# A change to a kernel

A Trainium2 kernel in raw Bass. Each change is traced through the code before it is run; then its result is given, and at the end why.

## The inputs

From the reference program:

~~~python
D_MODEL = 1024
BATCH = 1
SEQ = 256
DEPTH = 1
F32 = jnp.float32
RMS_EPS = 1e-6
N_ATTN_HEADS = 8
ATTN_HEAD_DIM = 64
ATTN_W = N_ATTN_HEADS * ATTN_HEAD_DIM
IDX_HEADS = 16
IDX_DIM = 32
IDX_Q = IDX_HEADS * IDX_DIM
TOPK_MAX = 256
Q_BLOCK = 64
N_BUCKETS = 32
MAX_DISTANCE = 128
RWKV_HEADS = 8
RWKV_HEAD = 64
RWKV_W = RWKV_HEADS * RWKV_HEAD
DECAY_LORA = 64
ICLR_LORA = 64
GATE_LORA = 128
RWKV_IN = 3 * RWKV_W + DECAY_LORA + ICLR_LORA + GATE_LORA
GN_EPS = 64e-5
RWKV_START = 3 * ATTN_W + IDX_Q + IDX_DIM + IDX_HEADS
N_IN = RWKV_START + RWKV_IN + 2 * D_MODEL
IN_SPLITS = (ATTN_W, 2 * ATTN_W, 3 * ATTN_W, 3 * ATTN_W + IDX_Q,
             3 * ATTN_W + IDX_Q + IDX_DIM, RWKV_START,
             RWKV_START + RWKV_IN, RWKV_START + RWKV_IN + D_MODEL)
RWKV_SPLITS = (RWKV_W, 2 * RWKV_W, 3 * RWKV_W, 3 * RWKV_W + DECAY_LORA,
               3 * RWKV_W + DECAY_LORA + ICLR_LORA)
N_EXPERTS = 64
N_GROUPS = 8
TOPK_GROUPS = 4
MOE_TOPK = 8
EXPERT_FF = 256
def setup_inputs(seed=0):
    out = dict(first_inputs(seed))
    for name, value in second_inputs(seed + 1).items():
        if name != "x":
            out[name + "_2"] = value
    return out
def setup_inputs(seed=0):
    import zlib
    import numpy as np
    out = dict(_drawn_inputs(seed))
    spreads = {}
    factors = {'k_k': 5.738,
     'k_a': 5.149,
     'lnx_g': 5.054,
     'lnx_b': 5.701,
     'ev_norm_2': 2.919,
     'diff_lq1_2': 8.0,
     'diff_subln_2': 5.138,
     'mla_g_cq_2': 8.0,
     'mla_g_ckv_2': 8.0,
     'od_norm_2': 6.136,
     'xa_norm_2': 8.0,
     'xa_mem_norm_2': 8.0,
     'final_norm_2': 2.819}
    for name, (base, spread) in spreads.items():
        noise = np.random.default_rng([zlib.crc32(name.encode()), seed]).standard_normal(out[name].shape)
        drawn = base * np.exp(spread * noise) if base else spread * noise
        out[name] = jnp.asarray(drawn.astype(out[name].dtype))
    for name, factor in factors.items():
        out[name] = (out[name] * factor).astype(out[name].dtype)
    return out
~~~

## The kernel

This version passes the check below. Parts that the changes do not touch are left out, as marked.

~~~python
import math
from contextlib import ExitStack
import numpy as np
import concourse.bass as bass
from concourse import mybir
F32 = mybir.dt.float32
FR = mybir.dt.float32r
I32 = mybir.dt.int32
ACT = mybir.ActivationFunctionType
ALU = mybir.AluOpType
AX = mybir.AxisListType
P = 128
S = 256
TT = S // P
D = 1024
DC = D // P
DH = 64
QH = 8
# ... lines 19 to 21 left out
C = 64
NC = S // C
NE = 64
FF = 256
EC = FF // P
CAP = 64
FIXED, WIDE, WHOLE, TWINS, UNITS = 4, 4, 28, 16, 46
NOVF = UNITS // 2
NBLK = FIXED + WIDE + WHOLE + TWINS + NOVF
GRP = 8
LEAD = GRP - FIXED
# ... lines 33 to 35 left out
BIG = 1.0e30
TAKEN = -3.0e38
DECAY = math.exp(-0.5)
# ... lines 39 to 44 stand in the diff
_at = 0
for _name, _rows in COLS:
    COL[_name] = _at
# ... lines 48 to 68 left out
BLOCKS = block_order()
# ... lines 70 to 75 left out
def first_rows():
    rows, n = [], 0
    for kind, i in BLOCKS:
# ... lines 79 to 106 left out
    for n, (kind, i) in enumerate(BLOCKS):
        for half in range(2):
# ... lines 109 to 134 left out
class Stage:
    def __init__(self, nc, name):
        self.nc, self.name = nc, name
        self.ctx = ExitStack()
# ... lines 139 to 148 left out
        for sem in self.sems:
# ... lines 150 to 152 left out
    def sbuf(self, name, shape, dtype=F32):
        return self.ctx.enter_context(self.nc.sbuf_tensor(f"{self.name}_{name}", shape, dtype))
    def sem(self, name):
        sem = self.ctx.enter_context(self.nc.semaphore(f"{self.name}_{name}"))
        self.sems.append(sem)
        return sem
    def block(self):
        return self.nc.Block()
class Chain:
    def __init__(self, eng, sem):
        self.eng, self.sem, self.n = eng, sem, 0
    def step(self, ins):
        self.n += 1
        ins.then_inc(self.sem, 1)
        self.eng.wait_ge(self.sem, self.n)
        return ins
class Weights:
    def __init__(self, nc, ctx):
        self.slots = ctx.enter_context(nc.sbuf_tensor("weight_ring", [P, RING, SLOT], F32))
        self.landed = [ctx.enter_context(nc.semaphore(f"weights_landed_{i}")) for i in range(RING)]
        self.filled = ctx.enter_context(nc.semaphore("banks_filled"))
        self.n_filled = 0
        self.done_at = {}
        self.items = []
        self.index = {}
        self.issued = 0
        self.chosen = self.chosen_ready = None
        self.chosen_seen = False
        self.held = self.expert = None
    def plan(self, stage, key, source, chunks, cols):
        self.index[key] = len(self.items)
        self.items.append((stage, source, chunks, cols))
    def view(self, key):
        n = self.index[key]
        _, _, chunks, cols = self.items[n]
# ... lines 188 to 191 left out
    def load(self, sp, n):
        _, source, chunks, cols = self.items[n]
        if n >= RING:
            sp.wait_ge(self.filled, self.done_at[n - RING])
        dst = self.slots[:, n % RING, 0:chunks * cols].rearrange("p (c n) -> p c n", c=chunks)
# ... lines 197 to 208 left out
class Hybrid:
    def __init__(self, nc, dram, out):
        self.nc, self.dram, self.out = nc, dram, out
        self.ctx = ExitStack()
        self.layer, self.scan, self.mixing, self.shifts = ExitStack(), ExitStack(), ExitStack(), ExitStack()
        self.psum = self.ctx.enter_context(nc.psum_tensor("psum", [P, 8, 512], F32))
        self.w = Weights(nc, self.ctx)
        self.fetched = [self.ctx.enter_context(nc.semaphore(f"rows_{i}_fetched")) for i in range(8)]
# ... lines 217 to 220 left out
    def plan_weights(self):
        d, w = self.dram, self.w
        def wide(stage, name, src, rows_by_chunk, c0, ncols, step=None):
            rows = src.shape[0]
            nk = rows // P
            step = step or SLOT // nk
            how = "(c p) n -> p c n" if rows_by_chunk else "(p c) n -> p c n"
            for i in range(0, ncols, step):
                n = min(step, ncols - i)
                w.plan(stage, (name, i // step), src.rearrange(how, p=P)[:, :, c0 + i:c0 + i + n], nk, n)
        z = d["w_in"][0]
        ada = d["ada_w"][0].rearrange("(p c) n -> p c n", p=P)
# ... lines 233 to 243 stand in the diff
        wide("z", "w_v", z, False, W_V, 512)
        wide("z", "w_iq", z, False, W_IQ, 512)
        wide("dsa", "w_ga", z, False, W_GA, D)
# ... lines 247 to 251 left out
        wide("moe", "sh_gate", d["sh_gate"][0], False, 0, FF)
        wide("moe", "sh_up", d["sh_up"][0], False, 0, FF)
        wide("moe", "sh_down", d["sh_down"][0], True, 0, D)
        def expert(s, h, name, how, chunks, cols):
            kind, i = BLOCKS[s]
# ... lines 257 to 284 left out
        for i in range(2):
            stage = f"layer{i}"
# ... lines 287 to 294 left out
    def weight_loads(self, block, name):
# ... lines 296 to 299 left out
        done = set(names[:names.index(name) + 1]) if name in names else self.finished
# ... lines 301 to 313 left out
    def products(self, name, units):
# ... lines 315 to 326 left out
        with Stage(nc, name) as st:
            filled, base = w.filled, w.n_filled
            drained = {"act": st.sem("drained_by_act"), "dve": st.sem("drained_by_dve")}
            steps = {"act": st.sem("act_steps"), "dve": st.sem("dve_steps")}
            n = {"act": 0, "dve": 0}
            done = {}
# ... lines 333 to 345 left out
            def halves(t, item):
                _, _, chunks, cols = w.items[w.index[items[item]]]
# ... lines 348 to 364 left out
            with nc.Block() as block:
# ... lines 366 to 388 left out
                def drains(eng, who):
                    chain = Chain(eng, steps[who])
                    upto = splits(eng, who)
                    if first_split < len(items):
                        for i, (a, b) in enumerate(parts):
                            if who == "act":
                                nc.scalar.activation(oh[:, a:b], operand[:, a:b], ACT.Copy).then_inc(op_high, 1)
# ... lines 396 to 400 left out
                    for i, u in enumerate(units):
                        upto(u["item"] + 1)
                        if u["engine"] == who:
                            eng.wait_ge(filled, base + i + 1)
                            if u["order"] > 1:
                                eng.wait_ge(drained[who], u["order"] - 1)
                            u["drain"](eng, self.psum[:, i % BANKS, :], chain).then_inc(drained[who], 1)
# ... lines 408 to 413 left out
    def start(self):
        nc, d, w, ps = self.nc, self.dram, self.w, self.psum
# ... lines 416 to 418 left out
        self.ident = K("identity", [P, P])
# ... lines 420 to 423 left out
        self.rwT = K("rwkv_out", [P, 4, S], self.mixing)
        self.blockones = K("head_block_ones", [P, P], self.mixing)
# ... lines 426 to 429 left out
        self.levels = K("level_masks", [P, 6, C], self.scan, "right")
        self.pair = K("pair_masks", [P, 2, C], self.scan, "right")
        self.restart = K("chunk_restart", [P, S], self.scan, "right")
# ... lines 433 to 438 stand in the diff
            c1, gain = st.sbuf("c_silu", [P, DC]), st.sbuf("gain", [P, DC])
            stat, sq = st.sbuf("stat", [P, 8]), st.sbuf("square", [P, TT, D])
            diag, factor = st.sbuf("diagonal", [P, TT, P]), st.sbuf("factor", [P, S])
            m4, cols = st.sbuf("modulation_rows", [P, 512]), st.sbuf("modulation_columns", [P, 2, DC])
            (c_landed, ident_landed, x_landed, gain_landed, bias_landed, strict_landed, rows_landed) = (st.sem(x) for x in (
                "c_landed", "identity_landed", "x_landed", "gain_landed", "bias_landed", "strict_landed", "rows_landed"))
            (silu, repeated, x_turned, rows_turned, rows_copied, half_sum, summed, rooted, diag_made, spread, m4_made, cols_turned, cols_made,
             steps, normed, act_done) = (st.sem(x) for x in (
                 "silu_done", "c_repeated", "x_turned", "rows_turned", "rows_copied", "half_summed", "summed", "rooted", "diagonal_made",
                 "factors_spread", "modulation_rows_made", "columns_turned", "columns_made", "dve_steps", "normed", "features_by_act"))
# ... lines 449 to 459 left out
            base = w.n_filled
# ... lines 461 to 463 left out
            with nc.Block() as block:
                self.weight_loads(block, "mod1")
                @block.scalar
                def _(act):
                    act.dma_start(c1[:], d["c"][0].rearrange("(p c) -> p c", p=P)).then_inc(c_landed, 16)
                    act.dma_start(self.ident[:], d["c_ident"]).then_inc(ident_landed, 16)
                    for t in range(TT):
                        act.dma_start(self.x[:, t, :], d["x"][0, t * P:(t + 1) * P, :]).then_inc(x_landed, 16)
                    act.dma_start(self.brow[:], d["ada_b"][0].rearrange("(j n) -> j n", n=512)).then_inc(bias_landed, 16)
# ... lines 473 to 477 left out
                    nc.scalar.activation(sq[:, 1, :], self.x[:, 1, :], ACT.Square, accum_out=stat[:, 1:2]).then_inc(half_sum, 1)
# ... lines 479 to 481 left out
                    nc.scalar.activation(stat[:, 2:4], stat[:, 0:2], ACT.Sqrt).then_inc(rooted, 1)
                    for name, n in COLS:
                        src = d[name]
                        src = src[0] if name != "r_k" else src[0].rearrange("h e -> (h e)")
                        act.dma_start(rows[COL[name]:COL[name] + n, :], src.rearrange("(r p) -> r p", p=P)).then_inc(rows_landed, 16)
# ... lines 487 to 490 left out
                    for c in range(4, DC):
                        nc.scalar.activation(self.hT[:, c, :], self.hT[:, c, :], ACT.Identity, bias=cols[:, 0, c:c + 1],
                                             scale=cols[:, 1, c:c + 1]).then_inc(act_done, 1)
                    act.wait_ge(act_done, 4)
                @block.tensor
                def _(pe):
                    pe.wait_ge(ident_landed, 16)
                    pe.wait_ge(x_landed, 16 * TT)
                    for c in range(DC):
                        for t in range(TT):
                            o = (c % 2) * S + t * P
                            mm = nc.tensor.transpose(ps[:, c // 2, o:o + P], self.x[:, t, bass.DynSlice(c, P, DC)], self.ident[:, :])
# ... lines 503 to 505 left out
                    for k in range(DC):
                        self.matvec(pe, ("mod1", k), 4, k)
                        if k == 4:
                            pe.wait_ge(diag_made, TT)
                            pe.wait_ge(strict_landed, 16)
# ... lines 511 to 523 stand in the diff
                @block.vector
                def _(dve):
                    v, ch = nc.vector, Chain(dve, steps)
                    dve.wait_ge(ident_landed, 16)
                    v.tensor_copy(self.pick[:], self.ident[0:12, 0:12].unsqueeze(2).to_broadcast([12, 12, 32])).then_inc(repeated, 1)
                    dve.wait_ge(silu, 1)
                    v.tensor_copy(self.c32[:], c1[:].unsqueeze(2).to_broadcast([P, DC, 32])).then_inc(repeated, 1)
                    dve.wait_ge(x_landed, 16 * TT)
                    ch.step(v.tensor_tensor_reduce(out=sq[:, 0, :], in0=self.x[:, 0, :], in1=self.x[:, 0, :], scale=1.0, scalar=0.0,
# ... lines 533 to 536 left out
                    self.inverse_root(dve, ch, rooted, 1, stat[:, 0:2], stat[:, 2:4], stat[:, 4:6])
                    for t in range(TT):
                        v.tensor_scalar(diag[:, t, :], self.ident[:], stat[:, 2 + t:3 + t], None, ALU.mult).then_inc(diag_made, 1)
                    dve.wait_ge(spread, 1)
                    ch.step(v.tensor_copy(factor[:], ps[:, 5, 0:S]))
                    dve.wait_ge(x_turned, 1)
                    for b in range(4):
                        v.tensor_tensor(self.hT[:, 2 * b:2 * b + 2, :], ps[:, b, :].rearrange("p (c s) -> p c s", c=2),
                                        factor[:].unsqueeze(1).to_broadcast([P, 2, S]), ALU.mult).then_inc(normed, 1)
                    dve.wait_ge(normed, 4)
                    dve.wait_ge(w.filled, base + DC)
# ... lines 548 to 554 stand in the diff
                    for c in range(4):
                        ch.step(v.tensor_scalar(self.hT[:, c, :], self.hT[:, c, :], cols[:, 1, c:c + 1], cols[:, 0, c:c + 1],
                                                ALU.mult, ALU.add))
                    dve.wait_ge(rows_turned, 1)
                    v.tensor_copy(self.col[:], ps[:, 7, 0:NCOL]).then_inc(rows_copied, 1)
                    dve.wait_ge(rows_copied, 1)
    def matvec(self, pe, key, bank, k):
# ... lines 562 to 575 stand in the diff
        return self.col[p0:p1, at:at + 1]
    def count_unit(self, j, layer=0):
        w = self.w
        w.n_filled += 1
        w.done_at[w.index[(("xa_wkv", layer), j)]] = w.n_filled
        return w.n_filled
    def norm(self, name, x, dst, gain_dram, modulate=None, out_dram=None, tokens=None, normed=None, also=None):
        nc = self.nc
        with Stage(nc, name) as st:
            g = st.sbuf("gain", [P, D])
            y = st.sbuf("normed", [P, TT, D]) if normed is None else normed
            done = tokens if tokens is not None else y
            stat = st.sbuf("stat", [P, 8])
            landed, stored = st.sem("gain_landed"), st.sem("stored")
            half_sum, summed, rooted, ready, turned = (st.sem(s) for s in ("half_summed", "summed", "rooted", "ready", "turned"))
            drained, steps = {"act": st.sem("drained_by_act"), "dve": st.sem("drained_by_dve")}, st.sem("dve_steps")
            with nc.Block() as block:
                self.weight_loads(block, name)
                def drain(eng, who, copy):
                    for b in range(0 if who == "dve" else 1, 4, 2):
                        eng.wait_ge(turned, b + 1)
                        copy(dst[:, 2 * b:2 * b + 2, :],
                             self.psum[:, b, :].rearrange("p (c s) -> p c s", c=2)).then_inc(drained[who], 1)
                    eng.wait_ge(drained[who], 2)
                @block.scalar
                def _(act):
                    act.dma_start(g[:], gain_dram.partition_broadcast(P)).then_inc(landed, 16)
# ... lines 603 to 607 left out
                    nc.scalar.activation(stat[:, 2:4], stat[:, 0:2], ACT.Sqrt).then_inc(rooted, 1)
                    if out_dram is not None:
                        for t in range(TT):
                            act.wait_ge(ready, t + 1)
                            act.dma_start(out_dram[:, t, :], y[:, t, :]).then_inc(stored, 16)
                        act.wait_ge(stored, 16 * TT)
                    if dst is not None:
                        drain(act, "act", lambda out, src: nc.scalar.activation(out, src, ACT.Copy))
# ... lines 616 to 651 left out
    def hold(self, bank, n):
        for _ in range(n):
            self.nc.tensor.matmul(self.psum[:, bank, 0:S], self.ident[:, :], self.strict[:, 0, :], start=True, stop=True)
    def norm_twice(self, loads, early):
        nc, ps, d = self.nc, self.psum, self.dram
        x, dst = self.x, self.hT
        with Stage(nc, "ev_norm") as st:
            g, gc, ge = st.sbuf("gain", [P, D]), st.sbuf("gain_columns", [P, DC]), st.sbuf("even_gain_columns", [P, DC])
            y, sq, stat = st.sbuf("gained", [P, TT, D]), st.sbuf("square", [P, D]), st.sbuf("stat", [P, 16])
# ... lines 661 to 733 left out
    def to_features(self, key, item_chunks, actT, nk, m0, dst, engine, first=True, last=True, func=None, cols=P):
# ... lines 735 to 745 left out
    def to_tokens(self, key, actT, nk, c0, ncols, dst, engine, first=True, last=True):
# ... lines 747 to 771 left out
        for nm, dst in (("w_q", self.qT), ("w_k", self.kT)):
# ... lines 773 to 779 left out
    def rwkv(self):
        nc = self.nc
        with ExitStack() as keep:
            def T(name, shape):
                return keep.enter_context(nc.sbuf_tensor("rw_" + name, shape, F32))
            SC = [P, 4, S]
            gate, bonus, A, R, V, yT = (T(n, SC) for n in ("gate", "bonus", "A", "R", "V", "yT"))
# ... lines 787 to 795 left out
    def rwkv_prepare(self, gate, bonus, A, B, K, R, V, t1, pend):
        nc, col, w, ps = self.nc, self.column, self.w, self.psum
        SC = [P, 4, S]
        N = len(ZR_ORDER)
        with Stage(nc, "rwprep") as st:
# ... lines 801 to 804 left out
            iclr, pp, pprev = bonus, cum, decay
            stay, keep_k = st.sbuf("one_less_mu", [P, 14]), st.sbuf("one_less_k_a", [P, 4])
            (op_high, op_low, high_made, low_made, scaled, shifted, steps, columns_made, inputs_made, lora_filled, norm_filled,
             bonus_filled, decay_made, iclr_made, k_factor_made, squares_made, norms_made, cum_made, before_made, powers_made,
             products_made, rows_copied) = (st.sem(x) for x in (
                 "operand_high_made", "operand_low_made", "weights_high_made", "weights_low_made", "units_scaled", "units_shifted",
                 "dve_steps", "columns_made", "lora_inputs_made", "lora_filled", "norms_filled", "bonus_filled", "decay_made",
# ... lines 812 to 823 stand in the diff
            def halves(buf, t):
                return buf[:, t % 2, :].rearrange("p (c n) -> p c n", c=DC)
            def two(bank):
                return ps[:, bank, :].rearrange("p (c s) -> p c s", c=2)
            def quarter(b0, c):
                return ps[:, b0 + c // 2, (c % 2) * S:(c % 2 + 1) * S]
            with nc.Block() as block:
                self.weight_loads(block, "mod2")
                @block.tensor
                def _(pe):
                    def unit(t):
                        if t >= 3:
                            pe.wait_ge(shifted, t - 2)
                        if t == 0:
                            w.arrived(pe, ("w_zr", ZR_ORDER[0]))
                            wv = w.view(("w_zr", ZR_ORDER[0]))
# ... lines 840 to 846 left out
                        for j in range(2):
                            for k in range(DC):
                                for i, (a, b) in enumerate(ways):
# ... lines 850 to 855 left out
                                                  small[lo:hi, chunk, :], start=True, stop=True)
                        mm.then_inc(lora_filled, 1)
                    def head_sums(b0, sem):
# ... lines 859 to 885 stand in the diff
                    def high(t):
                        w.arrived(act, ("w_zr", ZR_ORDER[t]))
                        if t >= 3:
                            act.wait_ge(w.filled, done[t - 2])
                        a.activation(halves(wh, t), w.view(("w_zr", ZR_ORDER[t])), ACT.Copy).then_inc(high_made, 1)
                    def scale(t):
                        act.wait_ge(w.filled, done[t])
                        for j in range(2):
                            c = 2 * ZR_ORDER[t] + j
                            last = a.activation(dst[ZR_ORDER[t]][:, j, :], ps[:, t % 3, j * S:(j + 1) * S], ACT.Copy,
                                                scale=stay[:, c:c + 1])
                        last.then_inc(scaled, 1)
                    for lo, hi in parts:
                        a.activation(oh[:, lo:hi], self.hT[:, lo:hi], ACT.Copy).then_inc(op_high, 1)
# ... lines 900 to 933 left out
                    for b in range(2):
                        last = a.activation(t1[:, 2 * b:2 * b + 2, :], two(5 + b), ACT.Sqrt)
# ... lines 936 to 940 left out
                    act.wait_ge(before_made, 1)
                    act.wait_ge(powers_made, 1)
                    a.activation(pp[:], cum[:], ACT.Exp, scale=-DECAY).then_inc(powers_made, 1)
# ... lines 944 to 950 stand in the diff
                def _(dve):
                    v, ch = nc.vector, Chain(dve, steps)
                    def low(t):
                        dve.wait_ge(high_made, t)
                        v.tensor_tensor(halves(wl, t), w.view(("w_zr", ZR_ORDER[t])), halves(wh, t).bitcast(F32),
                                        ALU.subtract).then_inc(low_made, 1)
                    def shift(t):
                        dve.wait_ge(scaled, t + 1)
                        for j in range(2):
                            c = 2 * ZR_ORDER[t] + j
# ... lines 961 to 1019 left out
    def rwkv_chunks(self, head, B, K, V, BK, pend, gate, bonus, yT):
        nc = self.nc
        W = QH * DH
        with Stage(nc, "rwchunk") as st:
# ... lines 1024 to 1028 left out
            filled, act_done, steps = st.sem("filled"), st.sem("act_done"), st.sem("dve_steps")
# ... lines 1030 to 1098 left out
            with ExitStack() as scope, nc.Block() as block:
# ... lines 1100 to 1102 left out
                def product(b, a, x, sem):
                    for h in range(QH):
                        for lo in (0, C):
                            rows = slice(lo, lo + C)
# ... lines 1107 to 1109 left out
                def _(pe):
                    for q in range(2):
                        pe.wait_ge(xt_made, q + 1)
                        for h in range(QH):
                            for lo in (0, C):
                                rows = slice(lo, lo + C)
# ... lines 1116 to 1171 left out
            with Stage(nc, "rwseq") as s2:
# ... lines 1173 to 1175 left out
                with nc.Block() as block:
                    self.weight_loads(block, "rwseq")
                    @block.tensor
                    def _(pe):
# ... lines 1180 to 1205 left out
                        for n in range(NC):
# ... lines 1207 to 1214 left out
                            for h in range(QH):
                                mm = nc.tensor.matmul(out(n, 3, h), S_(h), head(3, h, t0, t1_), start=False, stop=False,
                                                      skip_group_check=True)
# ... lines 1218 to 1238 left out
                    def _(dve):
                        v = nc.vector
                        v.memset(state[:], 0.0).then_inc(dve_d, 1)
                        for n in range(NC):
# ... lines 1243 to 1251 left out
                            v.tensor_tensor(sv, sv, pend[:, :, n:n + 1].to_broadcast([P, 4, DH]), ALU.mult).then_inc(dve_d, 1)
                        dve.wait_ge(dve_d, 4 * NC + 1)
                    @block.scalar
                    def _(act):
                        for n in range(NC):
                            act.wait_ge(pe_done, 4 * n + 4)
                            nc.scalar.activation(yT[:, :, n * C:(n + 1) * C], by_head(ps[:, 6 + n % 2, 0:256]),
                                                 ACT.Copy).then_inc(act_d, 1)
                        act.wait_ge(act_d, NC)
        self.scan.close()
# ... lines 1262 to 1342 stand in the diff
        with Stage(nc, name) as st:
            logit = st.sbuf("logits", [P, 2, ns * TT, S])
            prob = st.sbuf("probs", [P, 2, ns * TT, S])
            pT = st.sbuf("probs_T", [P, 2, TT, S])
            nmax, rsum, rinv = (st.sbuf(x, [P, 2, ns * TT]) for x in ("neg_max", "row_sum", "row_inv"))
            scored, maxed, exped, normed, turned, copied, valued, stored = (st.sem(x) for x in (
                "scored", "maxed", "exped", "normed", "turned", "copied", "valued", "stored"))
            steps = st.sem("dve_steps")
            with nc.Block() as block:
                self.weight_loads(block, name)
                @block.tensor
                def _(pe):
                    for i in range(-1, n + 2):
# ... lines 1356 to 1363 left out
                        if 1 <= i <= n:
# ... lines 1365 to 1367 left out
                            else:
                                if i >= 4:
                                    pe.wait_ge(stored, i - 3)
# ... lines 1371 to 1379 left out
                        if i >= 2:
                            u = i - 2
                            pe.wait_ge(copied, u + 1)
                            if u >= 2:
                                pe.wait_ge(stored, u - 1)
# ... lines 1385 to 1443 left out
    def sparse_attention(self):
        nc, ps = self.nc, self.psum
        L = lambda n, s: self.keep(n, s, self.mixing)
        self.attnT = L("attn_out", [P, 4, S])
        rows = nc.dram_tensor("bias_rows", [QH, 2 * S], F32).ap()
        with Stage(nc, "dsa_keep") as keep:
            bias = keep.sbuf("bias", [P, QH, TT, S])
            with Stage(nc, "dsa") as st:
# ... lines 1452 to 1455 left out
                brow = st.sbuf("bias_row", [QH, 2 * S])
                vals, vout, stored, landed = st.sem("bias_values"), st.sem("bias_out"), st.sem("stored"), st.sem("landed")
                dots, drained, steps = st.sem("dots"), st.sem("drained"), st.sem("steps")
                w, gates = self.w, [("w_ga", i, self.ga) for i in range(4)] + [("w_gr", i, self.gr) for i in range(4)]
                base = w.n_filled
# ... lines 1461 to 1464 left out
                with nc.Block() as block:
                    self.weight_loads(block, "dsa")
                    @block.tensor
                    def _(pe):
# ... lines 1469 to 1481 left out
                        for g, (name, i, _) in enumerate(gates):
                            pe.wait_ge(drained, 8 + g + 1)
                            w.arrived(pe, (name, i))
                            wv = w.view((name, i))
# ... lines 1486 to 1491 left out
                    def _(act):
                        act.wait_ge(vout, 1)
                        act.dma_start(rows, brow[:]).then_inc(stored, 16)
                        act.wait_ge(stored, 16)
                        for h in range(QH):
                            src = bass.AP(tensor=rows.tensor, offset=h * 2 * S, ap=[[1, P], [P, TT], [1, S]])
                            act.dma_start(shifted[:, h], src).then_inc(landed, 16)
                        act.wait_ge(landed, 16 * QH)
                        for g, (_, i, dst) in enumerate(gates):
                            act.wait_ge(w.filled, base + g + 1)
                            nc.scalar.activation(dst[:, 2 * i:2 * i + 2, :], ps[:, g, :].rearrange("p (c s) -> p c s", c=2),
                                                 ACT.Sigmoid).then_inc(gated, 1)
                        act.wait_ge(gated, len(gates))
# ... lines 1505 to 1510 stand in the diff
                        for t in range(TT):
                            for b in range(8):
# ... lines 1513 to 1515 left out
                                w = self.iw[:, t, h0:h0 + 5:4].unsqueeze(2).to_broadcast([P, 2, S])
# ... lines 1517 to 1545 left out
    def mix_and_project(self):
        nc = self.nc
        units = []
        with Stage(nc, "mixtmp") as st:
            tmp = st.sbuf("tmp", [P, 512])
            for src, gate, key in ((self.attnT, self.ga, "w_attn_br"), (self.rwT, self.gr, "w_rwkv_br")):
                for i in range(2):
                    for j in range(2):
                        m = 4 * i + 2 * j
                        def drain(eng, bank, chain, m=m, gate=gate, key=key):
# ... lines 1556 to 1566 left out
    def residual(self, name, key, srcT, nk, c0, gate=None):
# ... lines 1568 to 1584 left out
    def moe(self):
        nc, ps, w, d = self.nc, self.psum, self.w, self.dram
# ... lines 1587 to 1590 left out
        with Stage(nc, "moe") as st:
# ... lines 1592 to 1605 left out
            NGRP, COLS = group(NBLK - 1) + 1, 2 * NBLK
            pos, posT = st.sbuf("place", [P, TT, NE]), st.sbuf("place_T", [NE, S])
            tab = [table[:, j * COLS:(j + 1) * COLS] for j in range(3)] + [table[:, 3 * COLS:]]
            order, cols, over = st.sbuf("order_key", [NE, NE]), st.sbuf("expert_columns", [NE, 12]), st.sbuf("over", [NE, NE])
# ... lines 1610 to 1614 left out
            chosen = st.sbuf("chosen_experts", [1, 2 * COLS], I32)
# ... lines 1616 to 1627 left out
            rows = nc.dram_tensor("expert_rows", [NBLK * CAP, D], F32).ap()
# ... lines 1629 to 1643 left out
            stored = [st.sem(f"block_out_{i}_stored") for i in range(3)]
            fetched = self.fetched
            w.chosen, w.chosen_ready = chosen, chosen_made
            base = w.n_filled
# ... lines 1648 to 1658 left out
            for s in range(NBLK):
                kind, last = BLOCKS[s][0], s + 1 if BLOCKS[s][0] == "wide" else s
# ... lines 1661 to 1682 left out
            def weights_of(name, s, h):
                kind = BLOCKS[s][0]
# ... lines 1685 to 1704 left out
            with nc.Block() as block:
                self.weight_loads(block, "moe")
                @block.tensor
                def _(pe):
                    for j, name in enumerate(("sh_gate", "sh_up")):
                        w.arrived(pe, (name, 0))
                        wv = w.view((name, 0))
# ... lines 1712 to 1727 left out
                    wv = w.view(("sh_down", 0))
# ... lines 1729 to 1734 left out
                    def gather(g, c):
                        n, c0 = DC * g + c, LEAD * CAP if g == 0 else 0
# ... lines 1737 to 2125 left out
    def memory_unit(self, pe, j, bank, layer=0):
        nc, w, ps = self.nc, self.w, self.psum
        key = (("xa_wkv", layer), j)
        w.arrived(pe, key)
        wv = w.view(key)
# ... lines 2131 to 2139 left out
        dst = self.mkT[:, 2 * j:2 * j + 2, :] if j < 4 else self.mv[:, :, (j - 4) * 256:(j - 3) * 256]
# ... lines 2141 to 2152 left out
    def unit(self, key, groups, dst, src_view, engine, first=True, last=True, scale=None, func=None):
# ... lines 2154 to 2162 left out
        lo, hi = slice(0, 32), slice(32, 64)
# ... lines 2164 to 2179 left out
        nc, ps, d = self.nc, self.psum, self.dram
# ... lines 2181 to 2386 left out
        nc, ps = self.nc, self.psum
# ... lines 2388 to 2501 left out
        nc, ps, w, d = self.nc, self.psum, self.w, self.dram
        last, NG, scale = i == 1, 16, 256 ** -0.5
# ... lines 2504 to 2509 left out
        base = w.n_filled
        for t, key in enumerate(keys):
            w.done_at[w.index[key]] = base + t + 1
        w.n_filled = base + len(keys)
# ... lines 2514 to 2522 left out
        N = S + TT
        two = lambda bank: bank.rearrange("p (c s) -> p c s", c=2)
# ... lines 2525 to 3010 left out
~~~

## The check

Each version is built for the chip and then run in the instruction-level simulator with its race detector on. The run must end, and the outputs must be finite and agree with the reference within bounds. A version can fail by a data race, a semaphore race, a deadlock, NaN or inf, wrong values, a read of memory that it has not written, or a refusal by the build. The simulator fills memory that was never written with NaN and refuses most reads of bytes that still belong to an earlier tile.

## Change 1, to the kernel above

~~~diff
--- before.py
+++ after.py
@@ -39,6 +39,8 @@
 W_Q, W_K, W_V, W_IQ, W_IK, W_IW = 0, 512, 1024, 1536, 2048, 2080
 W_ZR, W_GA, W_GR = 2096, 3888, 4912
 ZR_ORDER = (6, 2, 3, 0, 1, 4, 5)
+PREP_ORDER = (("zr", 0), ("zr", 1), ("mod", 0), ("zr", 2), ("mod", 1), ("zr", 3), ("mod", 2), ("mod", 3), ("zr", 4),
+              ("mod", 4), ("zr", 5), ("mod", 5), ("mod", 6), ("zr", 6), ("mod", 7))
 COLS = (("tshift_mu", 14), ("decay_w0", 4), ("iclr_a0", 4), ("k_k", 4), ("k_a", 4), ("r_k", 4),
         ("lnx_g", 4), ("lnx_b", 4), ("diff_subln_2", 1), ("mla_g_cq_2", 2), ("mla_g_ckv_2", 1))
 COL = {}
@@ -233,11 +235,17 @@
         for k in range(DC):
             w.plan("mod1", ("mod1", k), ada[:, k:k + 1, 0:2 * D], 1, 2 * D)
         zr = z.rearrange("(p c) n -> p c n", p=P)
-        for i in ZR_ORDER:
-            w.plan("zr", ("w_zr", i), zr[:, :, W_ZR + i * FF:W_ZR + (i + 1) * FF], DC, FF)
-        for k in range(2 * DC):
+        def modulation(stage, k):
             c0 = 2 * D * (1 + k // DC)
-            w.plan("mod2" if k < DC else "rwnorm", ("mod2", k), ada[:, k % DC:k % DC + 1, c0:c0 + 2 * D], 1, 2 * D)
+            w.plan(stage, ("mod2", k), ada[:, k % DC:k % DC + 1, c0:c0 + 2 * D], 1, 2 * D)
+        for kind, n in PREP_ORDER:
+            if kind == "zr":
+                c0 = W_ZR + ZR_ORDER[n] * FF
+                w.plan("mod2", ("w_zr", ZR_ORDER[n]), zr[:, :, c0:c0 + FF], DC, FF)
+            else:
+                modulation("mod2", n)
+        for k in range(DC, 2 * DC):
+            modulation("rwnorm", k)
         wide("z", "w_ikw", z, False, W_IK, 48)
         wide("z", "w_q", z, False, W_Q, 512)
         wide("z", "w_k", z, False, W_K, 512)
@@ -433,6 +441,7 @@
         self.c32 = K("c_repeated", [P, DC, 32], self.mixing)
         self.brow = K("modulation_bias", [12, 512], self.mixing)
         self.pick = K("bias_choice", [12, 12, 32], self.mixing)
+        self.mod_landed = self.ctx.enter_context(nc.semaphore("modulation_landed"))
         self.later_landed = self.ctx.enter_context(nc.semaphore("later_constants_landed"))
         with Stage(nc, "start") as st:
             rows = st.sbuf("param_rows", [NCOL, P])
@@ -511,13 +520,10 @@
                             nc.tensor.matmul(ps[:, 5, 0:S], ones, diag[:].rearrange("p t q -> p (t q)"), start=True,
                                              stop=True).then_inc(spread, 1)
                     pe.wait_ge(m4_made, 1)
-                    for v in range(2):
+                    for c in range(DC):
                         for half in range(2):
-                            j = 2 * v + half
-                            for c in range(DC):
-                                mm = nc.tensor.matmul(ps[half * DH:(half + 1) * DH, 6, v * DC + c:v * DC + c + 1],
-                                                      m4[:, bass.DynSlice(c, DH, DC)], self.ident[:, 32 * j:32 * j + 1],
-                                                      start=True, stop=True)
+                            mm = nc.tensor.matmul(ps[half * DH:(half + 1) * DH, 6, 4 * c:4 * c + 4],
+                                                  m4[:, bass.DynSlice(c, DH, DC)], self.ident[:, 0:P:32], start=True, stop=True)
                     mm.then_inc(cols_turned, 1)
                     pe.wait_ge(rows_landed, 16 * len(COLS))
                     nc.tensor.transpose(ps[:, 7, 0:NCOL], rows[:, :], self.ident[0:NCOL, 0:NCOL]).then_inc(rows_turned, 1)
@@ -548,7 +554,10 @@
                     v.tensor_copy(m4[:], ps[:, 4, :]).then_inc(m4_made, 1)
                     dve.wait_ge(gain_landed, 16)
                     dve.wait_ge(cols_turned, 1)
-                    ch.step(v.tensor_copy(cols[:].rearrange("p v c -> p (v c)"), ps[:, 6, 0:2 * DC]))
+                    for half in range(2):
+                        lo = half * DH
+                        ch.step(v.tensor_copy(cols[lo:lo + DH].rearrange("p v c -> p c v"),
+                                              ps[lo:lo + DH, 6, 0:4 * DC].rearrange("p (c v h) -> p c v h", c=DC, h=2)[:, :, :, half]))
                     v.scalar_tensor_tensor(out=cols[:, 1, :], in0=cols[:, 1, :], scalar=1.0, in1=gain[:], op0=ALU.add,
                                            op1=ALU.mult).then_inc(cols_made, 1)
                     dve.wait_ge(cols_made, 1)
@@ -562,14 +571,14 @@
         nc, w = self.nc, self.w
         w.arrived(pe, key)
         wv = w.view(key)
-        for j in range(4):
-            mm = nc.tensor.matmul(self.psum[32 * j:32 * j + 32, bank, :], self.c32[:, k, :], wv[:, 0, j * 512:(j + 1) * 512],
-                                  start=(k == 0), stop=False, skip_group_check=True)
-        if k == DC - 1:
+        if k % DC == 0:
             part = 0 if key[0] == "mod1" else 1 + key[1] // DC
             for j in range(4):
-                mm = nc.tensor.matmul(self.psum[32 * j:32 * j + 32, bank, :], self.pick[:, 4 * part + j, :], self.brow[:, :],
-                                      start=False, stop=True, skip_group_check=True)
+                nc.tensor.matmul(self.psum[32 * j:32 * j + 32, bank, :], self.pick[:, 4 * part + j, :], self.brow[:, :],
+                                 start=True, stop=False, skip_group_check=True)
+        for j in range(4):
+            mm = nc.tensor.matmul(self.psum[32 * j:32 * j + 32, bank, :], self.c32[:, k % DC, :], wv[:, 0, j * 512:(j + 1) * 512],
+                                  start=False, stop=(k % DC == DC - 1), skip_group_check=True)
         mm.then_inc(w.filled, 1)
     def column(self, name, i=0, p0=0, p1=P):
         at = COL[name] + i
@@ -812,12 +821,10 @@
                  "iclr_made", "k_factor_made", "squares_made", "norms_made", "cum_made", "before_made", "powers_made",
                  "bonus_products_made", "modulation_rows_copied"))
             base = w.n_filled
-            done = [base + t + 1 for t in range(N)]
-            for t, i in enumerate(ZR_ORDER):
-                w.done_at[w.index[("w_zr", i)]] = done[t]
-            for k in range(DC):
-                w.done_at[w.index[("mod2", k)]] = base + N + k + 1
-            w.n_filled = base + N + DC
+            done = [base + PREP_ORDER.index(("zr", t)) + 1 for t in range(N)]
+            for n, (kind, i) in enumerate(PREP_ORDER):
+                w.done_at[w.index[("w_zr", ZR_ORDER[i]) if kind == "zr" else ("mod2", i)]] = base + n + 1
+            w.n_filled = base + len(PREP_ORDER)
             dst = {6: small[:, 0:2, :], 2: kr[:, 0:2, :], 3: kr[:, 2:4, :], 0: R[:, 0:2, :], 1: R[:, 2:4, :],
                    4: V[:, 0:2, :], 5: V[:, 2:4, :]}
             parts = [(0, DC // 2), (DC // 2, DC)]
@@ -859,27 +866,34 @@
                         for c in range(4):
                             mm = nc.tensor.matmul(quarter(b0, c), self.blockones[:, :], t1[:, c, :], start=True, stop=True)
                         mm.then_inc(sem, 1)
+                    def modulation(*ks):
+                        for k in ks:
+                            self.matvec(pe, ("mod2", k), 7, k)
                     unit(0)
                     unit(1)
                     pe.wait_ge(self.later_landed, 16 * self.n_later)
                     pe.wait_ge(inputs_made, 2)
                     lora(0, DH, 0, 0, 3)
+                    modulation(0)
                     unit(2)
                     lora(DH, P, 512, 0, 5)
+                    modulation(1)
                     pe.wait_ge(decay_made, 1)
                     lora(0, P, 1024, 1, 3)
                     unit(3)
+                    modulation(2, 3)
                     pe.wait_ge(iclr_made, 1)
                     pe.wait_ge(squares_made, 1)
                     head_sums(5, norm_filled)
                     unit(4)
+                    modulation(4)
                     unit(5)
+                    modulation(5, 6)
                     unit(6)
+                    modulation(7)
                     pe.wait_ge(products_made, 1)
                     pe.wait_ge(k_factor_made, 2)
                     head_sums(3, bonus_filled)
-                    for k in range(DC):
-                        self.matvec(pe, ("mod2", k), 7, k)
                 @block.scalar
                 def _(act):
                     a = nc.scalar
@@ -944,7 +958,7 @@
                     a.activation(pprev[:], decay[:], ACT.Exp, scale=-DECAY).then_inc(powers_made, 1)
                     scale(5)
                     scale(6)
-                    act.wait_ge(w.filled, base + N + DC)
+                    act.wait_ge(w.filled, base + len(PREP_ORDER))
                     a.activation(self.mod_rows[:, 0, :], ps[:, 7, :], ACT.Copy).then_inc(rows_copied, 1)
                     act.wait_ge(rows_copied, 1)
                 @block.vector
@@ -1262,81 +1276,94 @@
         self.g2 = self.keep("gate_2", [P, D], self.layer, "right")
         self.mod = self.keep("modulation_2", [P, 3 * D], self.shifts, "right")
         with Stage(nc, "rwgn") as s2:
-            mean, sq = s2.sbuf("mean", [P, 4, S]), s2.sbuf("sq", [P, 4, S])
-            choose = s2.sbuf("row_choice", [P, 4, P])
-            chosen, widened, kept = s2.sem("choice_made"), s2.sem("rows_widened"), s2.sem("rows_kept")
+            sq, rest = s2.sbuf("sq", [P, 4, S]), s2.sbuf("rest", [P, 4, S])
+            warm = s2.sbuf("warm", [P, 1])
+            root, spread = s2.sbuf("root", [P, S]), s2.sbuf("head_choice", [P, 2, DH])
+            rows = nc.dram_tensor("modulation_rows", [2, 4, 512], F32).ap()
+            (mean_filled, var_filled, spread_filled, squared, chosen, var_made, rooted, inverted, steps, stored) = (
+                s2.sem(x) for x in ("means_filled", "variances_filled", "inverse_spread", "squared", "choice_made", "variance_made",
+                                    "rooted", "inverted", "dve_steps", "rows_stored"))
             ps, w = self.psum, self.w
+            INVERSE = (0, 1, 6, 7)
             row_copied, base = s2.sem("second_row_copied"), w.n_filled
             for k in range(DC):
                 w.done_at[w.index[("mod2", DC + k)]] = base + k + 1
             w.n_filled = base + DC
+            def two(bank):
+                return ps[:, bank, :].rearrange("p (c s) -> p c s", c=2)
             with nc.Block() as block:
                 self.weight_loads(block, "rwnorm")
-                pe2, dve2, act2, st2 = s2.sem("pe2"), s2.sem("dve2"), s2.sem("act2"), s2.sem("steps2")
                 @block.tensor
                 def _(pe):
                     for c in range(4):
                         mm = nc.tensor.matmul(ps[:, c // 2, (c % 2) * S:(c % 2 + 1) * S], self.blockones[:, :], yT[:, c, :],
                                               start=True, stop=True)
-                    mm.then_inc(pe2, 1)
-                    def widen(i):
-                        if i >= 4:
-                            pe.wait_ge(kept, i - 3)
-                        nc.tensor.matmul(ps[:, 4 + i % 4, :], choose[:, i % 4, :], self.mod_rows[:, i // 4, :], start=True,
-                                         stop=True).then_inc(widened, 1)
-                    pe.wait_ge(chosen, 1)
-                    for i in range(4):
-                        widen(i)
-                    pe.wait_ge(dve2, 1)
+                    mm.then_inc(mean_filled, 1)
+                    self.hold(5, 4)
+                    pe.wait_ge(squared, 1)
                     for c in range(4):
-                        mm = nc.tensor.matmul(ps[:, 2 + c // 2, (c % 2) * S:(c % 2 + 1) * S], self.blockones[:, :], sq[:, c, :],
+                        mm = nc.tensor.matmul(ps[32 * c:32 * c + 32, 2, 0:S], self.blockones[:, 0:P:4], sq[:, c, :],
                                               start=True, stop=True)
-                    mm.then_inc(pe2, 1)
-                    for k in range(DC):
-                        self.matvec(pe, ("mod2", DC + k), 0, k)
-                    pe.wait_ge(row_copied, 1)
-                    for i in range(4, 8):
-                        widen(i)
+                    mm.then_inc(var_filled, 1)
+                    for k in range(3):
+                        self.matvec(pe, ("mod2", DC + k), 3, DC + k)
+                    pe.wait_ge(chosen, 4)
+                    pe.wait_ge(inverted, 1)
+                    for c in range(4):
+                        lo = 32 * c
+                        mm = nc.tensor.matmul(ps[:, INVERSE[c], 0:S],
+                                              spread[lo:lo + 32].rearrange("p u m -> p (u m)"), root[lo:lo + 32, :],
+                                              start=True, stop=True)
+                    mm.then_inc(spread_filled, 1)
+                    for k in range(3, DC):
+                        self.matvec(pe, ("mod2", DC + k), 3, DC + k)
                 @block.vector
                 def _(dve):
-                    v, ch = nc.vector, Chain(dve, st2)
-                    dve.wait_ge(pe2, 1)
+                    v, ch = nc.vector, Chain(dve, steps)
+                    dve.wait_ge(mean_filled, 1)
                     for b in range(2):
-                        ch.step(v.scalar_tensor_tensor(out=yT[:, 2 * b:2 * b + 2, :].rearrange("p c s -> p (c s)"),
-                                                       in0=ps[:, b, :], scalar=-1.0 / DH,
-                                                       in1=yT[:, 2 * b:2 * b + 2, :].rearrange("p c s -> p (c s)"),
-                                                       op0=ALU.mult, op1=ALU.add))
-                    v.tensor_tensor(sq[:], yT[:], yT[:], ALU.mult).then_inc(dve2, 1)
-                    dve.wait_ge(pe2, 2)
-                    for b in range(2):
-                        last = v.tensor_scalar(mean[:, 2 * b:2 * b + 2, :].rearrange("p c s -> p (c s)"), ps[:, 2 + b, :],
-                                               1.0 / DH, 64e-5, ALU.mult, ALU.add)
-                        ch.step(last) if b == 0 else last.then_inc(dve2, 1)
-                    dve.wait_ge(act2, 1)
-                    ch.step(v.reciprocal(mean[:], mean[:]))
-                    ch.step(v.tensor_tensor(yT[:], yT[:], mean[:], ALU.mult))
+                        last = v.scalar_tensor_tensor(out=yT[:, 2 * b:2 * b + 2, :], in0=two(b), scalar=-1.0 / DH,
+                                                      in1=yT[:, 2 * b:2 * b + 2, :], op0=ALU.mult, op1=ALU.add)
+                    ch.step(last)
+                    v.tensor_tensor(sq[:], yT[:], yT[:], ALU.mult).then_inc(squared, 1)
+                    dve.wait_ge(squared, 1)
+                    ch.step(v.tensor_tensor(yT[:], yT[:], gate[:], ALU.mult))
+                    dve.wait_ge(var_filled, 1)
+                    v.tensor_scalar(root[:], ps[:, 2, 0:S], 1.0 / DH, 64e-5, ALU.mult, ALU.add).then_inc(var_made, 1)
+                    for c in range(2):
+                        v.scalar_tensor_tensor(out=rest[:, c, :], in0=bonus[:, c, :], scalar=self.column("lnx_b", c), in1=gate[:, c, :],
+                                               op0=ALU.add, op1=ALU.mult).then_inc(steps, 1)
+                    dve.wait_ge(rooted, 1)
+                    v.reciprocal(root[:], root[:]).then_inc(inverted, 1)
+                    for c in range(2, 4):
+                        v.scalar_tensor_tensor(out=rest[:, c, :], in0=bonus[:, c, :], scalar=self.column("lnx_b", c), in1=gate[:, c, :],
+                                               op0=ALU.add, op1=ALU.mult).then_inc(steps, 1)
+                    dve.wait_ge(spread_filled, 1)
                     for c in range(4):
-                        ch.step(v.tensor_scalar(yT[:, c, :], yT[:, c, :], self.column("lnx_g", c), self.column("lnx_b", c),
-                                                ALU.mult, ALU.add))
-                    ch.step(v.tensor_tensor(yT[:], yT[:], bonus[:], ALU.add))
-                    ch.step(v.tensor_tensor(self.rwT[:], yT[:], gate[:], ALU.mult))
+                        v.scalar_tensor_tensor(out=yT[:, c, :], in0=yT[:, c, :], scalar=self.column("lnx_g", c),
+                                               in1=ps[:, INVERSE[c], 0:S], op0=ALU.mult,
+                                               op1=ALU.mult).then_inc(steps, 1)
+                    dve.wait_ge(steps, ch.n + 8)
+                    v.tensor_tensor(self.rwT[:], yT[:], rest[:], ALU.add).then_inc(steps, 1)
+                    dve.wait_ge(steps, ch.n + 9)
                 @block.scalar
                 def _(act):
-                    nc.scalar.activation(choose[:], self.ident[:, 0:P:32].unsqueeze(2).to_broadcast([P, 4, P]),
-                                         ACT.Copy).then_inc(chosen, 1)
-                    def keep_row(i):
-                        act.wait_ge(widened, i + 1)
-                        dst = self.mod[:, i * 512:(i + 1) * 512] if i < 6 else self.g2[:, (i - 6) * 512:(i - 5) * 512]
-                        nc.scalar.activation(dst, ps[:, 4 + i % 4, :], ACT.Copy).then_inc(kept, 1)
-                    for i in range(4):
-                        keep_row(i)
-                    act.wait_ge(dve2, 2)
-                    nc.scalar.activation(mean[:], mean[:], ACT.Sqrt).then_inc(act2, 1)
+                    act.dma_start(rows[0], self.mod_rows[0:P:32, 0, :]).then_inc(stored, 16)
+                    nc.scalar.activation(warm[:], self.ident[:, 0:1], ACT.Sqrt)
+                    for c in range(4):
+                        lo = 32 * c
+                        nc.scalar.activation(spread[lo:lo + 32], self.ident[lo:lo + 32, lo:lo + 32:16].unsqueeze(2).to_broadcast([32, 2, DH]),
+                                             ACT.Copy).then_inc(chosen, 1)
+                    act.wait_ge(var_made, 1)
+                    nc.scalar.activation(root[:], root[:], ACT.Sqrt).then_inc(rooted, 1)
                     act.wait_ge(w.filled, base + DC)
-                    nc.scalar.activation(self.mod_rows[:, 1, :], ps[:, 0, :], ACT.Copy).then_inc(row_copied, 1)
-                    for i in range(4, 8):
-                        keep_row(i)
-                    act.wait_ge(kept, 8)
+                    nc.scalar.activation(self.mod_rows[:, 1, :], ps[:, 3, :], ACT.Copy).then_inc(row_copied, 1)
+                    act.wait_ge(row_copied, 1)
+                    act.dma_start(rows[1], self.mod_rows[0:P:32, 1, :]).then_inc(stored, 16)
+                    act.wait_ge(stored, 32)
+                    flat = rows.rearrange("a j n -> (a j n)")
+                    act.dma_start(self.mod[:], flat[0:3 * D].partition_broadcast(P)).then_inc(self.mod_landed, 16)
+                    act.dma_start(self.g2[:], flat[3 * D:4 * D].partition_broadcast(P)).then_inc(self.mod_landed, 16)
     def attend(self, name, units, scale, ns=1, neg_lam=None):
         nc, ps = self.nc, self.psum
         n = len(units)
@@ -1505,6 +1532,7 @@
                     @block.vector
                     def _(dve):
                         v, ch = nc.vector, Chain(dve, steps)
+                        dve.wait_ge(self.mod_landed, 32)
                         dve.wait_ge(vals, 1)
                         v.tensor_copy(brow[:], ps[0:QH, 0, :]).then_inc(vout, 1)
                         ch.step(v.tensor_scalar(msk[:], self.causal[:], -1.0, BIG, ALU.add, ALU.mult))
~~~

### Trace

1. The hunks, in order.
- `PREP_ORDER`: 15 items, interleaving 7 `zr` and 8 `mod`.
- `plan_weights`: ring order follows `PREP_ORDER`; `w_zr` moves from stage "zr" to "mod2".
- `start`: new semaphore `mod_landed`.
- `start` PE: 16 matmuls of 4 columns into bank 6, `rhs = ident[:, 0:P:32]`.
- `start` DVE: `cols` copied per half.
- `matvec`: bias matmuls first with `start=True`; weights with `start=False`.
- `rwkv_prepare`: new `done`, `done_at`; matvecs on bank 7 interleaved; final ACT wait.
- `rwgn`: rewritten; banks 0, 1, 2, 3, 5, 6, 7; `root`, `spread`, `rest`, `warm`; DRAM `rows`; DMAs fill `mod` and `g2`.
- `dsa` DVE: waits `mod_landed` 32.

2. Counts of `w.filled`. Positions from 1: zr0=1, zr1=2, mod0=3, zr2=4, mod1=5, zr3=6, mod2=7, mod3=8, zr4=9, mod4=10, zr5=11, mod5=12, mod6=13, zr6=14, mod7=15. PE issues unit(0), unit(1), mod 0, unit(2), mod 1, unit(3), mod 2, 3, unit(4), mod 4, unit(5), mod 5, 6, unit(6), mod 7. The two sequences agree, so `done` = base+1, 2, 4, 6, 9, 11, 14.

3. Ring reuse and deadlock. `high(t)` for t>=3 waits `done[t-2]`: high(3) needs base+2, high(6) needs base+9, both earlier in PE order than the unit that consumes them. Load n waits `done_at[n - RING]`, and items are consumed in plan order. ACT waits for item zr t ahead of PE; zr6 (item 13 from 0) needs item 13-RING done. `RING`, the places of the `high` calls and `weight_loads` are left out, so a cycle and the effect of the stage rename cannot be formed from the printed lines.

4. Columns in `start`. Matmul (c, half) writes `ps[half*64 + m, 6, 4c + j] = m4[32j, c + 8m]`. The old code used j = 2v + half. The new view `"p (c v h) -> p c v h"` has offset 4c + 2v + h, and picking h = half gives j = 2v + half into `cols[p, v, c]`. For c=7, half=1, v=1 that is column 31, j=3, as before. All 32 columns are written on both halves. Each matmul is `start=True, stop=True`; the Trainium skill, "PSUM — Partial Sum Buffer", says this clears bits and not data, so earlier columns survive. Both copies are chained before the `scalar_tensor_tensor`.

5. `matvec`. Each j opens its own quadrant with the bias, and zero regions are per bank and quadrant. `part`: mod1 gives 0; mod2 k=0 gives 1; k=8 gives 2, so `pick` indices reach 11 of 12. During prepare, units use banks `t % 3`, lora and head sums 3 to 6, so no other start lands on bank 7. Are `pick` and `brow` ready at k=0 in `start`? `pick` increments `repeated` before `c32` does, and `brow` increments `bias_landed`. PE's waits before the matvec loop are in lines 503 to 505, left out. The printed loop holds no `bias_landed` wait at k=7, where the old code first read `brow`, so any such wait on PE lies before the loop or inside unseen lines. No fault is shown.

6. `rwgn` variances. `blockones[:, 0:P:4]` has 32 columns: 0..60 belong to the first head (16), 64..124 to the second. Output partitions 32c..32c+15 hold the first head's sum, 32c+16..32c+31 the second's. All 128 partitions of bank 2, columns 0:256, are written before `var_filled`. The output start partition 96 is a listed tile position. `root` passes DVE (`var_made`), ACT (`rooted`), DVE (`inverted`), PE, each with a wait.

7. Spreading. `spread[lo+p, u, m]` is 1 when p = 16u. Output partition u*64+m receives `root[lo+16u]`, the right head. The four matmuls are different row tiles (lo = 0, 32, 64, 96) and write banks 0, 1, 6, 7, distinct, so the row-tile collision rule is met. `chosen` reaches 4 from four copies. Banks 0 and 1 were read by DVE's centring; `squared` follows `ch.step(last)` and PE waits on it first.

8. Row tiles on bank 3. The bias matmul has K=12 and the next weight matmul K=128, same bank and quadrant. Both start at partition 0; the skill's rule concerns different row tiles of one tiling mode, and these share row position 0. The old code had the same pair in reverse order.

9. DVE ordering in `rwgn`. Only the b=1 centring increments `steps`; the wait then covers it, and b=0 precedes it on a FIFO queue without its own increment. Whether the detector credits b=0 through the later increment is not stated in the Trainium skill; the unchanged code uses the `last.then_inc` form in `scale(t)` and for `t1`, across waits. `ch.n` is 2 after the gate product. Four `rest` and four scaling increments give 10 = `ch.n + 8`, then 11. Only DVE increments `steps`. Arithmetic: (y-mean)·gate·g·inv + (bonus+b)·gate equals the old formula.

10. `hold(5, 4)` writes bank 5, which nothing in the stage reads. Banks 6 and 7 were read by ACT in the previous block, closed by `act.wait_ge(act_d, NC)`. `warm` is written by an activation with no increment and never read; later ACT activations increment and are waited on before the block ends.

11. DRAM rows. `rows[0]` reads `mod_rows[0:P:32, 0, :]`, written in prepare and closed by `rows_copied`. `rows[1]` waits `row_copied`. `stored` is waited only at the full 32. Flat order: a=0 rows 0..3, a=1 rows 0..3; the first 6 go to `mod`, the last 2 to `g2`, matching old `keep_row`. The partition step of 32 stands in dim 0; the Trainium skill, "DMA: Bandwidth & Descriptors", objects only to partition steps in later dims. The old stage also defined nothing else in `mod`.

12. The two broadcast DMAs outlive the block. No engine waits on `mod_landed` in `rwgn`. The semaphore lives in `self.ctx`, so the stage does not clear it. The only wait is DVE's in `dsa`, at the full 32. `mod` and `g2` serve modulation after the mixer: `mix_and_project`, `residual`, `norm` come after `dsa` in the listing, and the call order is left out. The stage "z" projections read `hT`, not `mod`. Are the destination bytes free? `mod` and `g2` are allocated "right" after `self.scan.close()`, partly over the tensors that `self.scan` held, `levels`, `pair`, `restart` among them, whose readers finished in earlier blocks. Both stay allocated through their own stacks, so no stage tensor overlaps them while the DMAs fly.

13. Weighing. No printed line shows a fault certain on any schedule. Open points: the wait for `brow` at k=0 (step 5), ring depth with the interleaved order (step 3), and the build's acceptance of the strided operands. The riskiest new access is the pair of DMAs into `mod` and `g2` left in flight, closed by `dve.wait_ge(self.mod_landed, 32)`. The forecast is a pass, with a data race the likeliest alternative.

Verdict before the run: it passes the check (chance of passing: 62 in 100).

### Result

The version passed the check. It also gave the right result on a Trainium2 chip.

## Why change 1 passed

A near version failed with a data race:

~~~text
PsumBankConflict: PSUM bank conflict (core 0): PE WRITE(psum) and the earlier PE WRITE(psum) both use PSUM bank 0, partitions 0-31, and nothing orders them: the earlier instruction is PE instruction #1355 and engine PE is only synchronized with PE instructions through #1338. PSUM collision: two Tensor Engine matmuls from different row tiles (stationary operands at SBUF partitions 0 and 32, tiling mode 32x128) write the same PSUM bank quadrant (partitions 0-127 and 0-127) without ordering. The PE array runs different row tiles of one tiling mode concurrently; on trn2 this is NRT error 1004 (PSUM_COLLISION) at 4 or more fp32 columns per matmul and silently wrong sums at 1-2 columns.
[cut]
~~~

From that version to this one:

~~~diff
--- before.py
+++ after.py
@@ -1285,4 +1285,5 @@
                                     "rooted", "inverted", "dve_steps", "rows_stored"))
             ps, w = self.psum, self.w
+            INVERSE = (0, 1, 6, 7)
             row_copied, base = s2.sem("second_row_copied"), w.n_filled
             for k in range(DC):
@@ -1311,5 +1312,5 @@
                     for c in range(4):
                         lo = 32 * c
-                        mm = nc.tensor.matmul(ps[:, c // 2, (c % 2) * S:(c % 2 + 1) * S],
+                        mm = nc.tensor.matmul(ps[:, INVERSE[c], 0:S],
                                               spread[lo:lo + 32].rearrange("p u m -> p (u m)"), root[lo:lo + 32, :],
                                               start=True, stop=True)
@@ -1341,5 +1342,5 @@
                     for c in range(4):
                         v.scalar_tensor_tensor(out=yT[:, c, :], in0=yT[:, c, :], scalar=self.column("lnx_g", c),
-                                               in1=ps[:, c // 2, (c % 2) * S:(c % 2 + 1) * S], op0=ALU.mult,
+                                               in1=ps[:, INVERSE[c], 0:S], op0=ALU.mult,
                                                op1=ALU.mult).then_inc(steps, 1)
                     dve.wait_ge(steps, ch.n + 8)
~~~

The riskiest place is the four spreading matmuls in `rwgn`. Their stationary operand `spread[lo:lo + 32]` starts at partitions 0, 32, 64 and 96. These are four row tiles, each writing all 128 PSUM partitions, with no wait between them.

The Trainium skill, "PSUM — Partial Sum Buffer", states the deciding rule: different row tiles cannot access one bank at once, and software must keep them apart. The message agrees with it.

`INVERSE = (0, 1, 6, 7)` with `ps[:, INVERSE[c], 0:S]` gives each tile its own bank, clear of bank 2 (variances), bank 3 (`matvec`) and bank 5 (`hold`). DVE reads the same banks after `spread_filled`.

The near version wrote `ps[:, c // 2, (c % 2) * S:(c % 2 + 1) * S]`. That puts c=0 and c=1 in bank 0, columns 0:256 and 256:512. This matches the message: bank 0, stationary operands at partitions 0 and 32, mode 32x128, instruction #1355 unordered. Disjoint columns did not help. c=2 and c=3 share bank 1 likewise; the part of the message shown does not name that pair.

The same address pattern stands in the mean matmuls of both passing kernels. There `self.blockones[:, :]` spans all 128 rows, so only one row tile is involved.

The trace in hindsight. Step 7 decided it: four row tiles, banks 0, 1, 6, 7. One remark in step 12 is false: `def norm` stands before `sparse_attention`, which holds `dsa`, in the listing, not after it. The verdict did not rest on that remark. Step 13 ranked the `mod` and `g2` DMAs as riskiest; the near version failed at step 7's bank choice.

The pass settles, for this run, the `brow` wait at k=0, ring depth under `PREP_ORDER`, the strided operands, and b=0 being covered by the later increment.

Steps resting on left-out lines or a guess:
- Step 3: `RING`, `weight_loads`.
- Step 5: PE's early waits, the lora banks.
- Step 6: the contents of `blockones`.
- Step 9: the increment on `t1`.
- Step 12: call order, what stage "z" reads, the placement over `levels`, `pair`, `restart`.

To carry over. When a change adds back-to-back matmuls whose stationary operands are 32-partition slices at different start partitions, list the PSUM bank and quadrants each one writes: two row tiles of one tiling mode in one bank and quadrant need separate banks or quadrants, or a wait or an explicit drain between them, even at disjoint columns.
